# A change to a kernel

A Trainium2 kernel in Tile for eight cores. Each change is traced through the code before it is run; then its result is given, and at the end why.

## The inputs

From the reference program:

~~~python
D_MODEL = 1024
BATCH = 1
SEQ = 256
DEPTH = 2
MEM_LEN = 256
HEAD_DIM = 64
EPS = 1e-6
A_WIDTH = D_MODEL // 2
A_HEADS = A_WIDTH // HEAD_DIM
MOBA_BLOCK = 256
MOBA_TOPK = 3
MOBA_QCHUNK = 64
B_HEADS = 4
B_VW = D_MODEL // 4
B_DV = B_VW // B_HEADS
B_DK = B_DV // 2
B_KW = B_HEADS * B_DK
GATE_RANK = 16
GATE_TEMP = 16.0
GLA_CHUNK = 64
M_WIDTH = D_MODEL // 4
M_HEADS = 4
M_DH = M_WIDTH // M_HEADS
IN_SPLITS = (A_WIDTH, A_WIDTH, A_WIDTH, A_WIDTH,
             B_KW, B_KW, B_VW, B_VW, GATE_RANK,
             M_WIDTH, M_WIDTH)
IN_PROJ = sum(IN_SPLITS)
kernel_name = "hymba_moba_gla_mem_hybrid"
_drawn_inputs = setup_float32
def setup_float32(seed: int = 0) -> dict:
    key = jax.random.key(0)
    ks = jax.random.split(key, 16)
    f32 = jnp.float32
    def gain(k, shape):
        return 1.0 + 0.02 * jax.random.normal(k, shape, f32)
    return {
        "x": jax.random.normal(ks[0], (BATCH, SEQ, D_MODEL), f32),
        "mem": jax.random.normal(ks[1], (BATCH, MEM_LEN, D_MODEL), f32),
        "g_pre": gain(ks[2], (DEPTH, D_MODEL)),
        "w_in": jax.random.normal(ks[3], (DEPTH, D_MODEL, IN_PROJ), f32) * D_MODEL ** -0.5,
        "g_q_moba": gain(ks[4], (DEPTH, HEAD_DIM)),
        "g_k_moba": gain(ks[5], (DEPTH, HEAD_DIM)),
        "w_gate_up": jax.random.normal(ks[6], (DEPTH, GATE_RANK, B_KW), f32) * GATE_RANK ** -0.5,
        "b_gate_up": 0.1 * jax.random.normal(ks[7], (DEPTH, B_KW), f32),
        "g_gla_out": gain(ks[8], (DEPTH, B_DV)),
        "g_mem": gain(ks[9], (DEPTH, D_MODEL)),
        "w_mem_kv": jax.random.normal(ks[10], (DEPTH, D_MODEL, 2 * M_WIDTH), f32) * D_MODEL ** -0.5,
        "g_q_mem": gain(ks[11], (DEPTH, M_DH)),
        "g_k_mem": gain(ks[12], (DEPTH, M_DH)),
        "w_out": jax.random.normal(ks[13], (DEPTH, D_MODEL, D_MODEL), f32) * (D_MODEL * 2 * DEPTH) ** -0.5,
    }
def setup_float32(seed=0):
    import zlib
    import numpy as np
    out = dict(_drawn_inputs(seed))
    spreads = {}
    factors = {'mem': 2.72,
     'g_pre': 5.843,
     'g_q_moba': 8.0,
     'g_k_moba': 8.0,
     'w_gate_up': 2.781,
     'b_gate_up': 6.282,
     'g_gla_out': 8.0,
     'g_mem': 8.0,
     'g_q_mem': 8.0,
     'g_k_mem': 8.0}
    for name, (base, spread) in spreads.items():
        noise = np.random.default_rng([zlib.crc32(name.encode()), seed]).standard_normal(out[name].shape)
        drawn = base * np.exp(spread * noise) if base else spread * noise
        out[name] = __import__('jax').numpy.asarray(drawn.astype(out[name].dtype))
    for name, factor in factors.items():
        out[name] = (out[name] * factor).astype(out[name].dtype)
    return out
def setup_inputs():
    return {k: jnp.asarray(v).astype(jnp.bfloat16) for k, v in setup_float32(0).items()}
~~~

## The kernel

This version passes the check below.

~~~python
import numpy as np
import ml_dtypes
import concourse.bass as bass
from concourse import mybir
BF = mybir.dt.bfloat16
F32 = mybir.dt.float32
FR = mybir.dt.float32r
AF = mybir.ActivationFunctionType
OP = mybir.AluOpType
AX = mybir.AxisListType
EPS = 1e-6
GROUPS = [list(range(8))]
def input_shard_spec():
    return {}
def _levels():
    t = np.arange(128)
    mats, masks = [], []
    for s in (64, 32, 16, 8, 4, 2, 1):
        ref = (t // (2 * s)) * 2 * s + s - 1
        lo, hi = np.minimum(ref, t), np.maximum(ref, t)
        mats.append((t[:, None] > lo[None, :]) & (t[:, None] <= hi[None, :]))
        same = (t[:, None] // (2 * s)) == (t[None, :] // (2 * s))
        masks.append(same & ((t % (2 * s)) < s)[:, None] & ((t % (2 * s)) >= s)[None, :])
    masks.append(np.eye(128, dtype=bool))
    mats.append(np.zeros((128, 128), bool))
    mats.append(t[:, None] <= t[None, :])
    mats.append(t[:, None] > t[None, :])
    mats = np.stack(mats, 1).astype(np.uint8)
    half = np.zeros((128, 4, 2, 64), np.uint8)
    for n, m in enumerate(masks):
        g, b = n % 4, n // 4
        if n == 0:
            half[:, g, b] = m[:, 64:128]
        else:
            half[0:64, g, b] = m[0:64, 0:64]
            half[64:128, g, b] = m[64:128, 64:128]
    return mats.reshape(128, 1280), half.reshape(128, 512)
def _consts():
    mats, masks = _levels()
    i = np.arange(256)
    bias = np.zeros((8, 128, 384), np.float32)
    for h in range(8):
        b = np.where(i[None, :] <= i[:, None], (2.0 ** -(h + 1)) * i[None, :], -1e30)
        bias[h, :, 0:128] = b[0:128, 0:128]
        bias[h, :, 128:384] = b[128:256, :]
    bf = lambda a: a.astype(ml_dtypes.bfloat16)
    return bf(np.eye(128)), np.concatenate([mats, masks], axis=1), bf(bias)
def kernel(tc, ins, outs):
    ET = mybir.EngineType
    with tc.manual_schedule(engines={ET.PE, ET.Activation, ET.DVE}):
        _kernel(tc, ins, outs)
def _kernel(tc, ins, outs):
    nc = tc.nc
    out = outs[0]
    ident_np, pack_np, bias_np = _consts()
    ident_d = nc.inline_tensor(ident_np, name="cident")
    pack_d = nc.inline_tensor(pack_np, name="cpack")
    bias_d = nc.inline_tensor(bias_np, name="cbias")
    with tc.sbuf_pool(name="sb", bufs=1) as pool, tc.psum_pool(name="pu", bufs=1) as pu, tc.psum_pool(name="pq", bufs=1) as pq, tc.psum_pool(name="pt", bufs=1) as pt, tc.psum_pool(name="pm", bufs=4) as pm:
        def T(name, shape, dt=F32):
            return pool.tile(shape, dt, name=name)
        def M(shape, dt=F32):
            return pm.tile(shape, dt, name="m")
        def PU():
            return pu.tile([128, 2, 512], F32, name="U")
        def PQ():
            return pq.tile([128, 256], F32, name="qk")
        def PT():
            return pt.tile([128, 512], F32, name="tok")
        hot = T("hot", [128, 512], BF)
        nc.vector.memset(hot[:], 0.0)
        def warm(n, ps=None):
            ps = M([128, 512]) if ps is None else ps
            for _ in range(n):
                nc.tensor.matmul(ps[:], lhsT=hot[:, 0:128], rhs=hot[:, 0 : ps.shape[1]], start=True, stop=True)
        hpe = nc.tensor.snap(nc.tensor.partition_id() % 2)
        warm(5)
        ident_bf = T("ident_bf", [128, 128], BF)
        identb = ident_bf[:]
        x_s = T("x_s", [128, 2, 1024], BF)
        vec = T("vec", [16, 128], BF)
        vecm = T("vecm", [16, 128], BF)
        nc.sync.dma_start(out=x_s[:, 0, :], in_=ins["x"][0, 0:128, :])
        nc.scalar.dma_start(out=ident_bf[:], in_=ident_d[:, :])
        nc.sync.dma_start(out=x_s[:, 1, :], in_=ins["x"][0, 128:256, :])
        nc.scalar.dma_start(out=vec[:], in_=ins["g_pre"].rearrange("l (k p) -> (l k) p", p=128))
        nc.scalar.preload_act_table_set("natural_log_exp_and_others")
        ps_ = nc.sync.partition_id()
        pv_ = nc.vector.partition_id()
        hv = nc.vector.snap(pv_ % 2)
        hgs = nc.sync.snap(ps_ // 2)
        hgp = nc.gpsimd.snap(nc.gpsimd.partition_id() // 2)
        wgu = T("wgu", [16, 2, 32], BF)
        bgu = T("bgu", [128, 2, 32], BF)
        ggla = T("ggla", [128, 2, 64], BF)
        vec2 = T("vec2", [8, 64], BF)
        nc.gpsimd.dma_start(out=wgu[:], in_=ins["w_gate_up"].rearrange("l r c -> r l c")[:, :, bass.ds(hgp * 32, 32)])
        nc.gpsimd.dma_start(out=bgu[:], in_=ins["b_gate_up"][:, bass.ds(hgp * 32, 32)].partition_broadcast(128))
        WC = 608
        ZC, VA, GA, VG, GG, GM, AQ, AK, BQ, BK, MQ = 0, 32, 96, 160, 224, 288, 352, 416, 480, 512, 544
        wb = [T(f"wb{l}", [128, 8, WC], BF) for l in range(2)]
        wr0 = T("wr0", [128, 8, WC], FR)
        mem_s = T("mem_s", [128, 2, 1024], BF)
        wm = [T(f"wm{l}", [128, 8, 128], BF) for l in range(2)]
        woA = [T(f"woA{l}", [128, 8, 128], BF) for l in range(2)]
        woG = [T(f"woG{l}", [128, 4, 128], BF) for l in range(2)]
        pack = T("pack", [128, 1792], mybir.dt.uint8)
        bias = T("bias", [128, 384], BF)
        x_o = T("x_o", [128, 2, 128], BF)
        def load_w(l, names):
            w = ins["w_in"][l].rearrange("(k p) c -> p k c", p=128)
            segs = {
                "rb": (ZC, None, 16), "bq": (BQ, 2048 + 32 * hgs, 32), "bk": (BK, 2176 + 32 * hgs, 32),
                "mq": (MQ, 2832 + 64 * hgs, 64), "aq": (AQ, 64 * ps_, 64), "ak": (AK, 512 + 64 * ps_, 64),
                "va": (VA, 1024 + 64 * ps_, 64), "vg": (VG, 2304 + 64 * hgs, 64),
                "ga": (GA, 1536 + 64 * ps_, 64), "gg": (GG, 2560 + 64 * hgs, 64), "gm": (GM, 3088 + 64 * hgs, 64),
            }
            for nm in names.split():
                dst, c, n = segs[nm]
                sl = slice(2816, 2832) if c is None else bass.ds(c, n)
                nc.sync.dma_start(out=wb[l][:, :, dst : dst + n], in_=w[:, :, sl])
        def load_m(l):
            wmd = ins["w_mem_kv"][l].rearrange("(k p) c -> p k c", p=128)
            nc.sync.dma_start(out=wm[l][:, :, 0:64], in_=wmd[:, :, bass.ds(hgs * 64, 64)])
            nc.sync.dma_start(out=wm[l][:, :, 64:128], in_=wmd[:, :, bass.ds(hgs * 64 + 256, 64)])
        def load_o(l):
            wod = ins["w_out"][l]
            cs = bass.ds(ps_ * 128, 128)
            a = wod[0:512, :].rearrange("(r p) c -> p r c", p=64)[:, :, cs]
            nc.sync.dma_start(out=woA[l][0:64, :, :], in_=a)
            nc.sync.dma_start(out=woG[l][0:64, :, :], in_=wod[512:768, :].rearrange("(h p) c -> p h c", p=64)[:, :, cs])
            nc.sync.dma_start(out=woG[l][64:128, :, :], in_=wod[768:1024, :].rearrange("(h p) c -> p h c", p=64)[:, :, cs])
        load_w(0, "rb")
        nc.sync.dma_start(out=pack[:], in_=pack_d[:, :])
        load_w(0, "bq bk mq aq ak")
        nc.sync.dma_start(out=mem_s[:], in_=ins["mem"][0].rearrange("(t p) c -> p t c", p=128))
        nc.sync.dma_start(out=vecm[:], in_=ins["g_mem"].rearrange("l (k p) -> (l k) p", p=128))
        for n, nm in enumerate(("g_q_moba", "g_k_moba", "g_q_mem", "g_k_mem")):
            nc.sync.dma_start(out=vec2[2 * n : 2 * n + 2, :], in_=ins[nm][:, :])
        load_m(0)
        nc.sync.dma_start(out=bias[:], in_=bias_d[bass.ds(ps_, 1), :, :].squeeze(0))
        load_w(0, "va ga vg gg gm")
        load_w(1, "rb")
        nc.sync.dma_start(out=ggla[:], in_=ins["g_gla_out"][:, :].partition_broadcast(128))
        nc.sync.dma_start(out=x_o[:], in_=ins["x"][0].rearrange("(t p) c -> p t c", p=128)[:, :, bass.ds(ps_ * 128, 128)])
        load_o(0)
        load_m(1)
        load_w(1, "aq ak bq bk mq vg gg gm")
        def dup_o(l):
            nc.gpsimd.tensor_copy(woA[l][64:128, :, :], woA[l][0:64, :, :])
        epst = T("epst", [128, 1])
        nc.vector.memset(epst[:], EPS)
        ones2 = T("ones2", [128, 2], FR)
        nc.vector.memset(ones2[:].bitcast(F32), 1.0)
        blk = T("blk", [128, 128], FR)
        nc.vector.memset(blk[:].bitcast(F32), 0.0)
        nc.vector.memset(blk[0:64, 0:64].bitcast(F32), 1.0 / 64)
        nc.vector.memset(blk[64:128, 64:128].bitcast(F32), 1.0 / 64)
        flag = T("flag", [128, 1])
        fl2 = T("fl2", [128, 2])
        nc.vector.memset(fl2[:, 0:1], 0.0)
        nc.vector.memset(fl2[:, 1:2], 1.0)
        nc.vector.tensor_copy(flag[:], fl2[:, bass.ds(hv, 1)])
        vOz = T("vOz", [128, 2, 64], FR)
        nc.vector.memset(vOz[:].bitcast(F32), 0.0)
        ident = T("ident", [128, 128])
        identr = T("identr", [128, 128], FR)
        sel = T("sel", [128, 2, 4, 32], FR)
        nc.vector.memset(sel[:].bitcast(F32), 0.0)
        nc.vector.tensor_copy(identr[:], identb)
        nc.gpsimd.tensor_copy(ident[:], identb)
        for a in range(2):
            p = slice(32 * a, 32 * a + 32)
            nc.vector.tensor_copy(sel[p, a], ident_bf[p, 32 * a : 32 * a + 32].unsqueeze(1).to_broadcast([32, 4, 32]))
        junk = T("junk", [128, 1024], BF)
        def sumsq_rows(src, ss, t):
            nc.scalar.activation(junk[:], src[:, t, :], AF.Square, accum_out=ss[:, t : t + 1])
        ss_x = T("ss_x", [128, 2])
        sumsq_rows(x_s, ss_x, 0)
        vT_ps = M([128, 16], BF)
        nc.tensor.transpose(vT_ps[:], vec[:], ident_bf[0:16, 0:16])
        vT = T("vT", [128, 16])
        nc.vector.tensor_copy(vT[:], vT_ps[:])
        gown = T("gown", [128, 1])
        nc.vector.tensor_copy(gown[:], vT[:, bass.ds(pv_ + 8, 1)])
        def transposes(src, k2):
            ps = M([128, 2, 256], BF)
            for kk in range(2):
                k = 2 * k2 + kk
                for t in range(2):
                    nc.tensor.transpose(ps[:, kk, t * 128 : t * 128 + 128], src[:, t, k * 128 : k * 128 + 128], identb)
            return ps
        def conv(eng, a, b):
            (eng.copy if eng is nc.scalar else eng.tensor_copy)(wr0[:, :, a:b], wb[0][:, :, a:b])
        hT0 = T("hT0", [128, 8, 256], FR)
        r_ps = pt.tile([16, 256], F32, name="tok")
        def rank_in(ks):
            for k in ks:
                nc.tensor.matmul(r_ps[:], lhsT=wr0[:, k, 0:16], rhs=hT0[:, k, :], start=(k == 0), stop=(k == 7))
        for k2 in range(4):
            ps = transposes(x_s, k2)
            k = 2 * k2
            nc.vector.tensor_scalar_mul(hT0[:, k, :], ps[:, 0, :], vT[:, k : k + 1])
            if k2 == 0:
                conv(nc.vector, 0, 16)
            if k2 < 3:
                nc.scalar.mul(hT0[:, k + 1, :], ps[:, 1, :], vT[:, k + 1 : k + 2])
            else:
                nc.vector.tensor_scalar_mul(hT0[:, k + 1, :], ps[:, 1, :], vT[:, k + 1 : k + 2])
        rank_in(range(8))
        sumsq_rows(x_s, ss_x, 1)
        wguf = T("wguf", [16, 32], FR)
        nc.vector.tensor_copy(wguf[:], wgu[:, 0, :])
        r0 = T("r0", [16, 256], FR)
        nc.vector.tensor_copy(r0[:], r_ps[:])
        def head_gains_mm():
            ps = pt.tile([128, 24], BF, name="tok")
            nc.tensor.transpose(ps[0:64, 0:8], vec2[:], ident_bf[0:8, 0:8])
            nc.tensor.transpose(ps[:, 8:24], vecm[:], ident_bf[0:16, 0:16])
            return ps[0:64, 0:8], ps[:, 8:24]
        def head_gains(v2_ps, vm_ps):
            vTm = T("vTm", [128, 16])
            nc.vector.tensor_copy(vTm[:], vm_ps)
            v2 = T("v2", [64, 8])
            nc.vector.tensor_copy(v2[:], v2_ps)
            gqk = T("gqk", [64, 4])
            for a in range(2):
                nc.vector.scalar_tensor_tensor(
                    out=gqk[:, 2 * a : 2 * a + 2], in0=v2[:, 4 * a : 4 * a + 2], scalar=0.125,
                    in1=v2[:, 4 * a + 2 : 4 * a + 4], op0=OP.mult, op1=OP.mult)
            return gqk, vTm
        def gate_weight_a(l, ps=None):
            ps = M([16, 8, 128], BF) if ps is None else ps
            for k in range(8):
                nc.tensor.transpose(ps[:, k, :], wb[l][:, k, 0:16], identb)
            return ps
        def gate_weight_c(l, ps):
            rbT = T(f"rbT{l}", [16, 8, 128], BF)
            for h in range(2):
                nc.vector.tensor_copy(rbT[:, 4 * h : 4 * h + 4, :], ps[:, 4 * h : 4 * h + 4, :])
            return rbT
        def gate_weight_b(l, rbT, ps):
            for k in range(8):
                nc.tensor.matmul(ps[:, k, :], lhsT=rbT[:, k, :], rhs=wgu[:, l, :], start=True, stop=True)
            nc.scalar.copy(wb[l][:, :, 0:32], ps[:])
        def row_scales(ss, name):
            lnv = T(name + "ln", [128, 2])
            rr = T(name, [128, 2, 4])
            nc.scalar.activation(lnv[:], ss[:], AF.Ln, bias=epst[:], scale=1.0 / 1024)
            nc.vector.tensor_scalar(out=rr[:, :, 2], in0=ss[:], scalar1=EPS / 1024, scalar2=EPS * EPS, op0=OP.mult, op1=OP.add)
            nc.scalar.activation(rr[:, :, 0], lnv[:], AF.Exp, scale=-0.5)
            nc.scalar.activation(rr[:, :, 1], lnv[:], AF.Exp, scale=-1.0)
            nc.vector.tensor_scalar_mul(rr[:, :, 3], rr[:, :, 2], 32.0)
            return rr
        memT = T("memT", [128, 8, 256], FR)
        ss_m = T("ss_m", [128, 2])
        mkT = [T(f"mkT{l}", [128, 256], FR) for l in range(2)]
        mv = [T(f"mv{l}", [128, 2, 64], FR) for l in range(2)]
        msq, mvT, mrk = [None] * 2, [None] * 2, [None] * 2
        wmr = [T(f"wmr{l}", [128, 8, 128], FR) for l in range(2)]
        def mem_weights(l, half, eng):
            eng.tensor_tensor(
                out=wmr[l][:, :, 64 * half : 64 * half + 64], in0=wm[l][:, :, 64 * half : 64 * half + 64],
                in1=vTm[:, 8 * l : 8 * l + 8].unsqueeze(2).to_broadcast([128, 8, 64]), op=OP.mult)
        def mem_mm(l, ps=None):
            ps = M([128, 256]) if ps is None else ps
            for k in range(8):
                nc.tensor.matmul(ps[:], lhsT=wmr[l][:, k, :], rhs=memT[:, k, :], start=(k == 0), stop=(k == 7))
            return ps
        def mem_norm_a(l, ps):
            msq[l] = T(f"msq{l}", [128, 256], FR)
            nc.scalar.activation(msq[l][:], ps[:], AF.Square)
        def mem_vT(l, ps):
            mvT[l] = T(f"mvT{l}", [64, 256])
            nc.scalar.copy(mvT[l][:], ps[64:128, :])
        def mem_norm_mm(l, ps=None):
            ps = M([128, 256]) if ps is None else ps
            for t in range(2):
                nc.tensor.matmul(ps[:, t * 128 : t * 128 + 128], lhsT=e2m[:, t, :], rhs=identr[:], start=(t == 0), stop=False)
            nc.tensor.matmul(ps[:], lhsT=blk[:], rhs=msq[l][:], start=False, stop=True)
            return ps
        def mem_norm_b(l, ps):
            mrk[l] = T(f"mrk{l}", [64, 256])
            nc.scalar.activation(mrk[l][:], ps[0:64, :], AF.Ln)
            nc.scalar.activation(mrk[l][:], mrk[l][:], AF.Exp, scale=-0.5)
        def mem_kT(l, ps):
            nc.vector.scalar_tensor_tensor(out=mkT[l][64:128, :], in0=ps[0:64, :], scalar=gqk[:, 2 + l : 3 + l], in1=mrk[l][:], op0=OP.mult, op1=OP.mult)
        def mem_v_mm(l):
            ps = M([128, 2, 64])
            for t in range(2):
                nc.tensor.transpose(ps[:, t, :], mvT[l][:, t * 128 : t * 128 + 128], ident[0:64, 0:64])
            return ps
        def mem_v(l, ps):
            nc.vector.tensor_tensor(out=mv[l][:], in0=ps[:], in1=rr_m[:, :, 0:1].to_broadcast([128, 2, 64]), op=OP.mult)
        def mm8(dst, lhs, rhs, start=True, stop=True, ks=range(8)):
            for k in ks:
                nc.tensor.matmul(dst, lhsT=lhs(k), rhs=rhs(k), start=start and k == 0, stop=stop and k == 7)
        def trn(dst, a, ks=range(8)):
            mm8(dst, lambda k: wr0[:, k, a : a + 128], lambda k: hT0[:, k, :], ks=ks)
        def tok(s, i, ks=range(8)):
            if s.l == 0:
                mm8(s.U[:, i, VA:AQ], lambda k: hT0[:, k, i * 128 : i * 128 + 128], lambda k: wr0[:, k, VA:AQ], ks=ks)
                return
            a, b = ((VA, GG), (VA, VG), (VG, AQ))[i]
            mm8(s.Us[i][:, 0 : b - a], lambda k: s.hk(i, k), lambda k: s.w[:, k, a:b], ks=ks)
        class Layer:
            pass
        def prep(l, ss):
            s = Layer()
            s.l = l
            s.n = lambda a: f"{a}_{l}"
            n = s.n
            s.rr = row_scales(ss, n("rr"))
            s.e2b = T(n("e2b"), [128, 2, 128], FR)
            if l:
                nc.gpsimd.tensor_copy(s.e2b[:], s.rr[:, :, 2:3].to_broadcast([128, 2, 128]))
            if l == 0:
                prep_own(s)
            return s
        def prep_own(s):
            n = s.n
            s.ro = T(n("ro"), [128, 4])
            nc.vector.tensor_copy(s.ro[:], s.rr[:, bass.ds(hv, 1), :].squeeze(1))
            s.f0 = T(n("f0"), [128, 1])
            nc.vector.tensor_tensor(out=s.f0[:], in0=s.rr[:, 0, 1:2], in1=flag[:], op=OP.mult)
        def gate_exp(s):
            l, n = s.l, s.n
            zt = T(n("zt"), [128, 2, 32])
            for t in range(2):
                nc.vector.scalar_tensor_tensor(out=zt[:, t, :], in0=s.z[:, t, 0:32], scalar=s.rr[:, t, 0:1], in1=bgu[:, l, :], op0=OP.mult, op1=OP.add)
            za = T(n("za"), [128, 2, 32])
            nc.vector.scalar_tensor_tensor(out=za[:], in0=zt[:], scalar=-1.0, in1=zt[:], op0=OP.mult, op1=OP.min)
            nc.scalar.activation(za[:], za[:], AF.Exp)
            nc.scalar.activation(za[:], za[:], AF.Ln, bias=1.0)
            s.zt, s.za = zt, za
        def gate_in(s):
            s.z = M([128, 2, 32])
            for t in range(2):
                nc.tensor.matmul(s.z[:, t, :], lhsT=r0[:, t * 128 : t * 128 + 128], rhs=wguf[:], start=True, stop=True)
        def gate_la(s):
            n = s.n
            s.la = T(n("la"), [128, 32], FR)
            nc.vector.scalar_tensor_tensor(out=s.la[:], in0=s.zt[:, bass.ds(hv, 1), :].squeeze(1), scalar=0.0,
                                           in1=s.za[:, bass.ds(hv, 1), :].squeeze(1), op0=OP.min, op1=OP.subtract)
            s.la0 = T(n("la0"), [128, 32], FR)
            nc.vector.scalar_tensor_tensor(out=s.la0[:], in0=s.zt[:, 0, :], scalar=0.0, in1=s.za[:, 0, :], op0=OP.min, op1=OP.subtract)
        def decay_mm(s):
            s.E = M([128, 4, 128])
            for b in range(2):
                for g in range(4):
                    nc.tensor.matmul(s.E[32 * g : 32 * g + 32, b, :], lhsT=s.la[:], rhs=mats[:, 4 * b + g, :], start=True, stop=True)
            nc.tensor.matmul(s.E[0:32, 2, :], lhsT=s.la[:], rhs=mats[:, 8, :], start=True, stop=True)
            nc.tensor.matmul(s.E[0:32, 3, :], lhsT=s.la0[:], rhs=mats[:, 9, :], start=True, stop=True)
        def head_sq(s):
            s.sq = T(s.n("sq"), [128, 256], FR)
            nc.scalar.activation(s.sq[:], s.QK[:], AF.Square)
        def head_ss(s):
            s.ss_ps = M([128, 256])
            for t in range(2):
                nc.tensor.matmul(s.ss_ps[:, t * 128 : t * 128 + 128], lhsT=s.e2b[:, t, :], rhs=identr[:], start=(t == 0), stop=False)
            nc.tensor.matmul(s.ss_ps[:], lhsT=blk[:], rhs=s.sq[:], start=False, stop=True)
        def head_rs(s):
            s.rq = T(s.n("rq"), [128, 256])
            nc.scalar.activation(s.rq[:], s.ss_ps[:], AF.Ln)
            nc.scalar.activation(s.rq[:], s.rq[:], AF.Exp, scale=-0.5)
        def head_qk(s):
            s.qT = T(s.n("qT"), [64, 256], FR)
            s.kT = T(s.n("kT"), [64, 256], FR)
            nc.vector.scalar_tensor_tensor(out=s.qT[:], in0=s.QK[0:64, :], scalar=gqk[:, s.l : s.l + 1], in1=s.rq[0:64, :], op0=OP.mult, op1=OP.mult)
            nc.vector.tensor_tensor(out=s.kT[:], in0=s.QK[64:128, :], in1=s.rq[64:128, :], op=OP.mult)
        def own_evac(s):
            s.uo = T(s.n("uo"), [128, 128], FR)
            s.k0 = T(s.n("k0"), [32, 128])
            if s.l:
                nc.vector.tensor_copy(s.uo[:], s.UK[:, 0:128])
                nc.vector.tensor_copy(s.k0[:], s.UK[32:64, 128:256])
            else:
                nc.vector.tensor_copy(s.uo[:], s.UK[:, bass.ds(hv * 128, 128)])
                nc.vector.tensor_copy(s.k0[:], s.UK[32:64, 0:128])
        def rep_mm(s):
            s.rep = M([128, 2, 128])
            for a in range(2):
                nc.tensor.matmul(s.rep[:, a, :], lhsT=sel[0:64, a].rearrange("p g d -> p (g d)"), rhs=s.uo[0:64, :], start=True, stop=True)
        def mem_init(s):
            n = s.n
            s.P = [T(n(f"P{i}"), [128, w], BF) for i, w in enumerate((128, 256, 256))]
            s.nm = [T(n(f"nm{i}"), [128, 1]) for i in range(3)]
            s.Z = [T(n(f"Z{i}"), [128, 1]) for i in range(3)]
            s.rz = [T(n(f"rz{i}"), [128, 1]) for i in range(3)]
            s.sqm = T(n("sqm"), [128, 128], FR)
            s.rqm = T(n("rqm"), [128, 1])
            s.PTA = T(n("PTA"), [128, 3, 128], FR)
            s.PTM = T(n("PTM"), [128, 2, 128], FR)
            s.oAs = T(n("oAs"), [128, 2, 64], BF)
            s.oGM = T(n("oGM"), [128, 2, 64], BF)
        def mem_sq(s):
            nc.scalar.activation(s.sqm[64:128, :], s.uo[64:128, :], AF.Square)
        def mem_logits(s):
            if not hasattr(s, "SM"):
                s.SM = M([128, 264])
            nc.tensor.matmul(s.SM[:, 0:256], lhsT=s.uo[64:128, :], rhs=mkT[s.l][64:128, :], start=True, stop=True)
        def mem_ss(s):
            nc.tensor.matmul(s.SM[:, 256:258], lhsT=s.sqm[64:128, :], rhs=ones2[64:128, :], start=True, stop=True)
        def mem_max(s):
            nc.vector.tensor_reduce(out=s.nm[2][:], in_=s.SM[:, 0:256], op=OP.max, axis=AX.X, negate=True)
        def mem_rs(s):
            nc.scalar.activation(s.rqm[:], s.SM[:, 256:257], AF.Ln, bias=s.ro[:, 2:3], scale=1.0 / 64)
            nc.scalar.activation(s.rqm[:], s.rqm[:], AF.Exp, scale=-0.5)
        def mem_nm(s):
            nc.vector.tensor_tensor(out=s.nm[2][:], in0=s.nm[2][:], in1=s.rqm[:], op=OP.mult)
        def mem_exp(s):
            nc.scalar.activation(s.P[2][:], s.SM[:, 0:256], AF.Exp, scale=s.rqm[:], bias=s.nm[2][:], accum_out=s.Z[2][:])
        def decay_exp(s):
            s.X = T(s.n("X"), [128, 2, 128])
            nc.scalar.activation(s.X[:], s.E[:, 0:2, :], AF.Exp, scale=1.0 / 16)
        def decay_exp_c(s):
            s.Xc = T(s.n("Xc"), [32, 2, 128])
            nc.scalar.activation(s.Xc[:], s.E[0:32, 2:4, :], AF.Exp, scale=1.0 / 16)
        def decay_qk(s, which=(0, 1)):
            n = s.n
            if 0 in which:
                s.Fq = T(n("Fq"), [128, 2, 128], FR)
                s.Fk = T(n("Fk"), [128, 2, 128], FR)
            for a in which:
                F = (s.Fq, s.Fk)[a]
                nc.vector.tensor_tensor(out=F[:], in0=s.X[:], in1=s.rep[:, a : a + 1, :].to_broadcast([128, 2, 128]), op=OP.mult)
        def decay_qk_c(s):
            n = s.n
            s.Fc = T(n("Fc"), [32, 2, 128], FR)
            nc.gpsimd.tensor_tensor(out=s.Fc[:, 0, :], in0=s.Xc[:, 0, :], in1=s.uo[0:32, :], op=OP.mult)
            nc.gpsimd.tensor_tensor(out=s.Fc[:, 1, :], in0=s.Xc[:, 1, :], in1=s.k0[:], op=OP.mult)
        def own_values(s):
            for h in range(2):
                p = slice(64 * h, 64 * h + 64)
                nc.vector.tensor_scalar_mul(vOz[p, h, :], s.vgo(p), s.ro[p, 1:2])
        def a_values(s):
            s.vA = T(s.n("vA"), [128, 2, 64], FR)
            if s.l == 0:
                nc.vector.tensor_tensor(out=s.vA[:], in0=s.va, in1=s.rr[:, :, 0:1].to_broadcast([128, 2, 64]), op=OP.mult)
                return
            for t in range(2):
                nc.vector.tensor_scalar_mul(s.vA[:, t, :], s.vas[t], s.rr[:, t, 0:1])
        def cross_values(s):
            s.v0 = T(s.n("v0"), [128, 64], FR)
            nc.vector.tensor_scalar_mul(s.v0[:], s.vg0, s.f0[:])
        def views(s):
            s.gt = T(s.n("gt"), [128, 4, 64])
            s.ge = T(s.n("ge"), [128, 4, 64])
            if s.l == 0:
                U = s.U = PU()
                s.va, s.ga, s.vg0 = U[:, :, VA:GA], [U[:, t, GA:VG] for t in range(2)], U[:, 0, VG:GG]
                s.vgo = lambda p: U[p, bass.ds(hv, 1), VG:GG].squeeze(1)
                s.ggm = U[:, bass.ds(hv, 1), GG:AQ].squeeze(1)
                return
            s.Us = [PT(), PQ(), None]
            s.vas, s.ga = [u[:, 0:64] for u in s.Us[:2]], [u[:, 64:128] for u in s.Us[:2]]
            s.vg0 = s.Us[0][:, 128:192]
        def own_view(s):
            s.Us[2] = M([128, 192])
            s.vgo = lambda p: s.Us[2][p, 0:64]
            s.ggm = s.Us[2][:, 64:192]
        def gates_in(s, i):
            if i < 2:
                nc.vector.tensor_scalar(out=s.gt[:, i, :], in0=s.ga[i], scalar1=s.rr[:, i, 0:1], scalar2=-80.0, op0=OP.mult, op1=OP.max)
            else:
                nc.vector.tensor_scalar(out=s.gt[:, 2:4, :].rearrange("p a b -> p (a b)"), in0=s.ggm,
                                        scalar1=s.ro[:, 0:1], scalar2=-80.0, op0=OP.mult, op1=OP.max)
        def gates_act(s, i, c=slice(0, 4)):
            if i == 0:
                nc.scalar.activation(s.ge[:, c, :], s.gt[:, c, :], AF.Exp, scale=-1.0)
                if c.stop == 4:
                    nc.gpsimd.tensor_tensor(out=s.gt[:, 2, :], in0=s.gt[:, 2, :], in1=ggla[:, s.l, :], op=OP.mult)
            elif i == 1:
                nc.scalar.activation(s.ge[:, c, :], s.ge[:, c, :], AF.Ln, bias=1.0)
            elif i == 2:
                nc.scalar.activation(s.ge[:, c, :], s.ge[:, c, :], AF.Exp, scale=-1.0)
            else:
                if c.stop == 4:
                    nc.gpsimd.tensor_tensor(out=s.gt[:, 2:4, :], in0=s.gt[:, 2:4, :], in1=s.ge[:, 2:4, :], op=OP.mult)
                if c.start == 0:
                    for t in range(2):
                        nc.vector.scalar_tensor_tensor(out=s.gt[:, t, :], in0=s.gt[:, t, :], scalar=s.rz[t][:], in1=s.ge[:, t, :], op0=OP.mult, op1=OP.mult)
        def a_bias(s):
            if not hasattr(s, "SA"):
                s.SA = M([128, 512])
            nc.tensor.matmul(s.SA[:, 0:128], lhsT=identb, rhs=bias[:, 0:128], start=True, stop=False)
            nc.tensor.matmul(s.SA[:, 128:384], lhsT=identb, rhs=bias[:, 128:384], start=False, stop=False)
        def a_logits(s):
            nc.tensor.matmul(s.SA[:, 0:128], lhsT=s.qT[:, 0:128], rhs=s.kT[:, 0:128], start=False, stop=False)
            nc.tensor.matmul(s.SA[:, 128:384], lhsT=s.qT[:, 128:256], rhs=s.kT[:], start=False, stop=True)
        def a_max(s, i):
            a, b = ((0, 128), (128, 384))[i]
            nc.vector.tensor_reduce(out=s.nm[i][:], in_=s.SA[:, a:b], op=OP.max, axis=AX.X, negate=True)
        def a_exp(s, i):
            a, b = ((0, 128), (128, 384))[i]
            nc.scalar.activation(s.P[i][:], s.SA[:, a:b], AF.Exp, bias=s.nm[i][:], accum_out=s.Z[i][:])
        def score_mm(s, gg):
            if gg and s.l == 0:
                att = [PT()[:, 0:128], PQ()[:, 0:128]]
            else:
                s.att = PU()
                att = [s.att[:, 0, 0:128], s.att[:, 1, 0:128]]
            if gg == 0:
                s.attm = T(s.n("attm"), [128, 4, 2, 64], FR)
            for b in range(2):
                for g2 in range(2):
                    g = 2 * gg + g2
                    p = slice(32 * g, 32 * g + 32)
                    if g == 0 and b == 0:
                        nc.tensor.matmul(att[0][:, 0:64], lhsT=s.Fk[p, 0, :], rhs=s.Fq[p, 0, 64:128], start=True, stop=True)
                        continue
                    for h in range(2):
                        c = slice(64 * h, 64 * h + 64)
                        nc.tensor.matmul(att[g2][c, 64 * b : 64 * b + 64], lhsT=s.Fk[p, b, c], rhs=s.Fq[p, b, c], start=True, stop=True)
            return att
        def score_mask(s, gg, att):
            if gg == 0 or s.l:
                nc.vector.tensor_tensor(
                    out=s.attm[:, 2 * gg : 2 * gg + 2].rearrange("p g b i -> p g (b i)"), in0=s.att[:, :, 0:128],
                    in1=masks[:, 2 * gg : 2 * gg + 2].rearrange("p g b i -> p g (b i)"), op=OP.mult)
                return
            for g2 in range(2):
                g = 2 * gg + g2
                nc.vector.tensor_tensor(
                    out=s.attm[:, g].rearrange("p b i -> p (b i)"), in0=att[g2],
                    in1=masks[:, g].rearrange("p b i -> p (b i)"), op=OP.mult)
        def score_cross(s):
            ps = M([128, 128])
            nc.tensor.matmul(ps[:], lhsT=s.Fc[:, 1, :], rhs=s.Fc[:, 0, :], start=True, stop=True)
            s.attc_ps = ps
        def score_cross_out(s):
            s.attc = T(s.n("attc"), [128, 128], FR)
            nc.scalar.copy(s.attc[:], s.attc_ps[:])
        def gla_pv(s):
            s.oG = M([128, 64])
            nc.tensor.matmul(s.oG[:], lhsT=s.attc[:], rhs=s.v0[:], start=True, stop=False)
            nc.tensor.matmul(s.oG[64:128, :], lhsT=s.attm[:, 0, 0, :], rhs=vOz[:, 0, :], start=False, stop=False)
            for g in range(4):
                for b in range(2):
                    if g == 0 and b == 0:
                        continue
                    for h in range(2):
                        c = slice(64 * h, 64 * h + 64)
                        nc.tensor.matmul(s.oG[c, :], lhsT=s.attm[:, g, b, :], rhs=vOz[:, h, :], start=False, stop=(g == 3 and b == 1))
        def gla_norm(s):
            n = s.n
            gsq = T(n("gsq"), [128, 64])
            gss = T(n("gss"), [128, 1])
            s.gr = T(n("gr"), [128, 1])
            s.gss = gss
            nc.scalar.activation(gsq[:], s.oG[:], AF.Square, accum_out=gss[:])
        def gla_norm_b(s):
            gss = s.gss
            nc.scalar.activation(gss[:], gss[:], AF.Ln, bias=s.ro[:, 3:4], scale=1.0 / 64)
            nc.scalar.activation(s.gr[:], gss[:], AF.Exp, scale=-0.5)
        def gla_out(s):
            nc.vector.scalar_tensor_tensor(out=s.oGM[:, 0, :], in0=s.oG[:], scalar=s.gr[:], in1=s.gt[:, 2, :], op0=OP.mult, op1=OP.mult)
        def m_pt(s):
            ps = M([128, 2, 128], BF)
            for i in range(2):
                nc.tensor.transpose(ps[:, i, :], s.P[2][:, 128 * i : 128 * i + 128], identb)
            s.PTMp = ps
        def m_pt_c(s):
            nc.scalar.copy(s.PTM[:], s.PTMp[:])
        def m_pv(s):
            oM = M([128, 64])
            for t in range(2):
                nc.tensor.matmul(oM[:], lhsT=s.PTM[:, t, :], rhs=mv[s.l][:, t, :], start=(t == 0), stop=(t == 1))
            s.oM = oM
        def m_out(s):
            nc.vector.scalar_tensor_tensor(out=s.oGM[:, 1, :], in0=s.oM[:], scalar=s.rz[2][:], in1=s.gt[:, 3, :], op0=OP.mult, op1=OP.mult)
        def recips(s, i):
            nc.vector.reciprocal(s.rz[i][:], s.Z[i][:])
        def a_pt(s, i):
            ps = M([128, i + 1, 128], BF)
            for j in range(i + 1):
                nc.tensor.transpose(ps[:, j, :], s.P[i][:, 128 * j : 128 * j + 128], identb)
            nc.vector.tensor_copy(s.PTA[:, i : 2 * i + 1, :], ps[:])
        def a_pt_all(s):
            ps = M([128, 3, 128], BF)
            for n, (i, j) in enumerate(((0, 0), (1, 0), (1, 1))):
                nc.tensor.transpose(ps[:, n, :], s.P[i][:, 128 * j : 128 * j + 128], identb)
            nc.vector.tensor_copy(s.PTA[:], ps[:])
        def a_pv(s):
            oA = M([128, 2, 64])
            nc.tensor.matmul(oA[:, 0, :], lhsT=s.PTA[:, 0, :], rhs=s.vA[:, 0, :], start=True, stop=True)
            nc.tensor.matmul(oA[:, 1, :], lhsT=s.PTA[:, 1, :], rhs=s.vA[:, 0, :], start=True, stop=False)
            nc.tensor.matmul(oA[:, 1, :], lhsT=s.PTA[:, 2, :], rhs=s.vA[:, 1, :], start=False, stop=True)
            s.oA = oA
        def a_out(s):
            nc.vector.tensor_tensor(out=s.oAs[:], in0=s.oA[:], in1=s.gt[:, 0:2, :], op=OP.mult)
        def send(s, src, name):
            ps = M([128, 128], BF)
            nc.tensor.transpose(ps[:], src[:].rearrange("p a b -> p (a b)"), identb)
            r = T(s.n(name), [128, 128], BF)
            nc.vector.tensor_copy(r[:], ps[:])
            return r
        def exchange(s):
            n = s.n
            gA = T(n("gA"), [128, 8, 128], BF)
            gG = T(n("gG"), [128, 8, 128], BF)
            with tc.collective(replica_groups=GROUPS, shared_outs=[gA[:], gG[:]], sems=2) as cc:
                s0, s1 = cc.sems
                def send_a():
                    sA = send(s, s.oAs, "sA")
                    return cc.remote_dma_broadcast_einops(gA[:], sA[:], remote_sem=s0, repeat="R p f -> S p R f")
                def send_g():
                    sG = send(s, s.oGM, "sG")
                    return cc.remote_dma_broadcast_einops(gG[:], sG[:], remote_sem=s1, repeat="R p f -> S p R f")
                a_out(s)
                m_out(s)
                i0 = send_a()
                warm(1)
                gla_out(s)
                i1 = send_g()
                during_e1(s.l)
                for q, n, g in ((s0, i0, gA), (s1, i1, gG)):
                    cc.wait_inc(q, n, acquire=[g[:]])
            return gA, gG
        x1 = T("x1", [128, 2, 128])
        xr = T("xr", [128, 2, 128])
        xTo = T("xTo", [128, 2, 128])
        xTg = T("xTg", [128, 2, 128])
        late = Layer()
        def during_e1(l):
            if l == 1:
                xr_ps = M([128, 2, 128])
                for t in range(2):
                    nc.tensor.transpose(xr_ps[:, t, :], x1[:, t, :], ident[:])
                nc.scalar.copy(xr[:], xr_ps[:])
                return
            nc.vector.tensor_scalar_mul(xTg[:], xTo[:], gown[:])
            rbT = gate_weight_c(1, late.rbp)
            late.mps = mem_mm(1, pq.tile([128, 256], F32, name="qk"))
            mem_norm_a(1, late.mps)
            gate_weight_b(1, rbT, pt.tile([128, 8, 32], F32, name="tok"))
            mem_vT(1, late.mps)
        mats = T("mats", [128, 10, 128], FR)
        conv(nc.gpsimd, BQ, MQ)
        conv(nc.gpsimd, MQ, WC)
        for h in range(2):
            nc.gpsimd.tensor_copy(mats[:, 5 * h : 5 * h + 5, :].rearrange("p a b -> p (a b)"), pack[:, 640 * h : 640 * h + 640])
        masks = pack[:, 1280:1792].rearrange("p (g b i) -> p g b i", g=4, b=2)
        s = prep(0, ss_x)
        mem_init(s)
        s.QK = PQ()
        s.UK = M([128, 256])
        trn(s.UK[:], BQ, range(4))
        gate_in(s)
        trn(s.UK[:], BQ, range(4, 8))
        conv(nc.vector, AQ, AK)
        conv(nc.scalar, AK, BQ)
        gate_exp(s)
        nc.vector.tensor_copy(s.e2b[:], s.rr[:, :, 2:3].to_broadcast([128, 2, 128]))
        gate_la(s)
        own_evac(s)
        sumsq_rows(mem_s, ss_m, 0)
        trn(s.QK[:], AQ)
        mTp = [transposes(mem_s, 0)]
        decay_mm(s)
        head_sq(s)
        rep_mm(s)
        head_ss(s)
        gains = head_gains_mm()
        decay_exp(s)
        head_rs(s)
        nc.vector.tensor_copy(memT[:, 0:2, :], mTp[0][:])
        decay_qk(s)
        gqk, vTm = head_gains(*gains)
        mem_weights(0, 1, nc.gpsimd)
        mem_weights(0, 0, nc.vector)
        decay_exp_c(s)
        mTp.append(transposes(mem_s, 1))
        nc.scalar.copy(memT[:, 2:4, :], mTp[1][:])
        mem_sq(s)
        conv(nc.gpsimd, VA, GA)
        decay_qk_c(s)
        conv(nc.gpsimd, GA, VG)
        conv(nc.gpsimd, VG, GG)
        mTp.append(transposes(mem_s, 2))
        head_qk(s)
        nc.vector.tensor_copy(memT[:, 4:6, :], mTp[2][:])
        mTp.append(transposes(mem_s, 3))
        nc.scalar.copy(memT[:, 6:8, :], mTp[3][:])
        sumsq_rows(mem_s, ss_m, 1)
        warm(1, PT())
        at0 = score_mm(s, 0)
        a_bias(s)
        a_logits(s)
        warm(1, PT())
        mps = mem_mm(0)
        score_mask(s, 0, at0)
        a_max(s, 0)
        a_max(s, 1)
        rr_m = row_scales(ss_m, "rr_m")
        e2m = T("e2m", [128, 2, 128], FR)
        nc.vector.tensor_copy(e2m[:], rr_m[:, :, 2:3].to_broadcast([128, 2, 128]))
        conv(nc.vector, GM, AQ)
        conv(nc.vector, GG, GM)
        a_exp(s, 0)
        mem_norm_a(0, mps)
        a_exp(s, 1)
        mem_vT(0, mps)
        score_cross(s)
        score_cross_out(s)
        at1 = score_mm(s, 1)
        xT_ps = M([128, 256], BF)
        for t in range(2):
            nc.tensor.transpose(xT_ps[:, t * 128 : t * 128 + 128], x_o[:, t, :], identb)
        score_mask(s, 1, at1)
        views(s)
        nps = mem_norm_mm(0)
        mem_norm_b(0, nps)
        a_pt_all(s)
        tok(s, 0)
        mem_kT(0, mps)
        tok(s, 1, range(2))
        mem_logits(s)
        mem_ss(s)
        tok(s, 1, range(2, 8))
        mvp = mem_v_mm(0)
        nc.vector.tensor_copy(xTo[:].rearrange("p t c -> p (t c)"), xT_ps[:])
        mem_weights(1, 0, nc.gpsimd)
        mem_weights(1, 1, nc.gpsimd)
        mem_max(s)
        mem_rs(s)
        mem_nm(s)
        mem_exp(s)
        own_g, a_g = slice(2, 4), slice(0, 2)
        m_pt(s)
        late.rbp = gate_weight_a(1, pt.tile([16, 8, 128], BF, name="tok"))
        warm(2, PQ())
        for i in range(3):
            gates_in(s, i)
        gates_act(s, 0)
        m_pt_c(s)
        own_values(s)
        cross_values(s)
        a_values(s)
        mem_v(0, mvp)
        gla_pv(s)
        a_pv(s)
        for i in range(3):
            recips(s, i)
        gates_act(s, 1)
        gates_act(s, 2)
        m_pv(s)
        warm(2, PQ())
        gates_act(s, 3)
        dup_o(0)
        gla_norm(s)
        gla_norm_b(s)
        gA, gG = exchange(s)
        def out_proj(l, gA, gG, swap):
            px = [M([128, 128]) for _ in range(2)]
            mm = lambda o, a, b, **kw: nc.tensor.matmul(o, lhsT=(b if swap else a), rhs=(a if swap else b), **kw)
            for r in range(8):
                for t in range(2):
                    p = slice(64 * t, 64 * t + 64)
                    mm(px[t][:], woA[l][p, r, :], gA[p, r, :], start=(r == 0), stop=False)
            for t in range(2):
                for h in range(4):
                    mm(px[t][:], woG[l][:, h, :], gG[:, 2 * h + t, :], start=False, stop=(h == 3))
            return px
        px = out_proj(0, gA, gG, False)
        hs = T("hs", [128, 2, 2, 128], BF)
        hd = T("hd", [128, 2, 128])
        hT1 = [T(f"hT1{a}", [128, 2, 8, 128], BF) for a in "hl"]
        x1q = T("x1q", [128, 2, 128], FR)
        ssp = T("ssp", [128, 2])
        ssg = T("ssg", [128, 8, 2])
        hdst = [hT1[a][:, t, :, :] for a in range(2) for t in range(2)]
        with tc.collective(replica_groups=GROUPS, shared_outs=hdst + [ssg[:]], sems=5) as cc:
            inc = []
            def part(a, t, add):
                nc.vector.scalar_tensor_tensor(out=hs[:, a, t, :], in0=px[t][:], scalar=gown[:], in1=add, op0=OP.mult, op1=OP.add)
                inc.append(cc.remote_dma_broadcast_einops(hdst[2 * a + t], hs[:, a, t, :], remote_sem=cc.sems[2 * a + t], repeat="R p f -> S p R f"))
            for t in range(2):
                part(0, t, xTg[:, t, :])
                nc.gpsimd.tensor_tensor(out=hd[:, t, :], in0=xTg[:, t, :], in1=hs[:, 0, t, :], op=OP.subtract)
            warm(2, PU()[:, 0, :])
            nps = mem_norm_mm(1, pt.tile([128, 256], F32, name="tok"))
            mem_norm_b(1, nps)
            for t in range(2):
                nc.vector.tensor_tensor(out=x1[:, t, :], in0=px[t][:], in1=xTo[:, t, :], op=OP.add)
            nc.scalar.activation(x1q[:], x1[:], AF.Square)
            mvp = mem_v_mm(1)
            warm(3, PU()[:, 0, :])
            pss = M([128, 2, 2])
            for t in range(2):
                nc.tensor.matmul(pss[:, t, :], lhsT=x1q[:, t, :], rhs=ones2[:], start=True, stop=True)
            nc.scalar.copy(ssp[:], pss[:, :, 0])
            i2 = cc.remote_dma_broadcast_einops(ssg[:], ssp[:], remote_sem=cc.sems[4], repeat="R p f -> S p R f")
            for t in range(2):
                part(1, t, hd[:, t, :])
            mem_kT(1, late.mps)
            mem_v(1, mvp)
            warm(1)
            for n in (0, 1):
                cc.wait_inc(cc.sems[n], inc[n], acquire=[hdst[n]])
            cc.wait_inc(cc.sems[4], i2, acquire=[ssg[:]])
            for n in (2, 3):
                cc.wait_inc(cc.sems[n], inc[n], acquire=[hdst[n]])
        for ap in (wb[1][:, 0, VA : VA + 1], wb[1][:, 0, GA : GA + 1], woA[1][0:64, 0, 0:1], woG[1][:, 0, 0:1]):
            nc.vector.memset(ap, 0.0)
        load_w(1, "va ga")
        load_o(1)
        dup_o(1)
        w1 = wb[1]
        z, QK = M([128, 2, 32]), PQ()
        own = lambda a: (lambda k: hT1[a][:, bass.ds(hpe, 1), k, :].squeeze(1))
        for t in range(2):
            mm8(z[:, t, :], lambda k: hT1[0][:, t, k, :], lambda k: w1[:, k, 0:32])
        qk = QK[:].rearrange("p (t c) -> p t c", t=2)
        wqk = lambda k: w1[:, k, AQ:BQ]
        wuk = lambda k: w1[:, k, BQ:WC]
        mm8(qk, wqk, lambda k: hT1[0][:, :, k, :], stop=False)
        ss1 = T("ss1", [128, 2])
        nc.vector.tensor_reduce(out=ss1[:], in_=ssg[:].rearrange("p r t -> p t r"), op=OP.add, axis=AX.X)
        s = prep(1, ss1)
        s.QK, s.z, s.w = QK, z, w1
        own1 = own(0)
        s.hk = lambda i, k: own1(k) if i == 2 else hT1[0][:, i, k, :]
        mem_init(s)
        s.UK = M([128, 256])
        mm8(s.UK[:, 0:128], wuk, own(0))
        mm8(s.UK[32:64, 128:256], lambda k: w1[:, k, BK:MQ], lambda k: hT1[0][:, 0, k, :])
        gate_exp(s)
        prep_own(s)
        gate_la(s)
        own_evac(s)
        mm8(qk, wqk, lambda k: hT1[1][:, :, k, :], start=False)
        head_sq(s)
        decay_mm(s)
        decay_exp(s)
        head_ss(s)
        head_rs(s)
        rep_mm(s)
        decay_exp_c(s)
        UL = M([128, 128])
        mm8(UL[:], wuk, own(1))
        views(s)
        own_view(s)
        tok(s, 2)
        decay_qk(s, (0,))
        decay_qk_c(s)
        head_qk(s)
        decay_qk(s, (1,))
        nc.vector.tensor_tensor(out=s.uo[64:128, :], in0=UL[64:128, :], in1=s.uo[64:128, :], op=OP.add)
        mem_sq(s)
        a_bias(s)
        a_logits(s)
        at0 = score_mm(s, 0)
        mem_logits(s)
        mem_ss(s)
        score_cross(s)
        score_cross_out(s)
        a_max(s, 0)
        a_max(s, 1)
        a_exp(s, 0)
        a_exp(s, 1)
        score_mask(s, 0, at0)
        mem_max(s)
        mem_rs(s)
        tok(s, 1)
        at1 = score_mm(s, 1)
        gates_in(s, 2)
        own_values(s)
        score_mask(s, 1, at1)
        mem_nm(s)
        mem_exp(s)
        tok(s, 0, range(3))
        a_pt(s, 0)
        a_pt(s, 1)
        tok(s, 0, range(3, 8))
        m_pt(s)
        m_pt_c(s)
        cross_values(s)
        gates_in(s, 0)
        gates_in(s, 1)
        for i in range(3):
            recips(s, i)
        gates_act(s, 0, a_g)
        gates_act(s, 0, own_g)
        gla_pv(s)
        a_values(s)
        gates_act(s, 1, a_g)
        gates_act(s, 1, own_g)
        gates_act(s, 2, a_g)
        gla_norm(s)
        gates_act(s, 2, own_g)
        gates_act(s, 3, own_g)
        gla_norm_b(s)
        a_pv(s)
        m_pv(s)
        gates_act(s, 3, a_g)
        warm(2)
        gA, gG = exchange(s)
        po = out_proj(1, gA, gG, True)
        ob = [T(f"ob{t}", [128, 128], BF) for t in range(2)]
        fin = [T(f"fin{t}", [128, 8, 128], BF) for t in range(2)]
        with tc.collective(replica_groups=GROUPS, shared_outs=[fin[0][:], fin[1][:]], sems=2) as cc:
            inc = []
            for t in range(2):
                nc.vector.tensor_tensor(out=ob[t][:], in0=po[t][:], in1=xr[:, t, :], op=OP.add)
                inc.append(cc.remote_dma_broadcast_einops(fin[t][:], ob[t][:], remote_sem=cc.sems[t], repeat="R p f -> S p R f"))
            for t in range(2):
                cc.wait_inc(cc.sems[t], inc[t], acquire=[fin[t][:]])
        for t in range(2):
            eng = nc.sync if t == 0 else nc.scalar
            eng.dma_start(out=out[0, t * 128 : t * 128 + 128, :], in_=fin[t][:].rearrange("p r c -> p (r c)"))
~~~

## The check

Each version is built for the chip and then run in the instruction-level simulator with its race detector on. The run must end, and the outputs must be finite and agree with the reference within bounds. A version can fail by a data race, a semaphore race, a deadlock, NaN or inf, wrong values, a read of memory that it has not written, or a refusal by the build. The simulator fills memory that was never written with NaN and refuses most reads of bytes that still belong to an earlier tile. Tile gives a tile its slot at its first write; tiles of one tag take their slots in the order in which the code first writes them, while other ready work may be reordered; a deadlock over slots is found when the kernel is built.

## Change 1, to the kernel above

~~~diff
--- before.py
+++ after.py
@@ -128,6 +128,8 @@
             cs = bass.ds(ps_ * 128, 128)
             a = wod[0:512, :].rearrange("(r p) c -> p r c", p=64)[:, :, cs]
             nc.sync.dma_start(out=woA[l][0:64, :, :], in_=a)
+            if l:
+                nc.sync.dma_start(out=woA[l][64:128, :, :], in_=a)
             nc.sync.dma_start(out=woG[l][0:64, :, :], in_=wod[512:768, :].rearrange("(h p) c -> p h c", p=64)[:, :, cs])
             nc.sync.dma_start(out=woG[l][64:128, :, :], in_=wod[768:1024, :].rearrange("(h p) c -> p h c", p=64)[:, :, cs])
         load_w(0, "rb")
@@ -263,13 +265,13 @@
                 out=wmr[l][:, :, 64 * half : 64 * half + 64], in0=wm[l][:, :, 64 * half : 64 * half + 64],
                 in1=vTm[:, 8 * l : 8 * l + 8].unsqueeze(2).to_broadcast([128, 8, 64]), op=OP.mult)
         def mem_mm(l, ps=None):
-            ps = M([128, 256]) if ps is None else ps
+            ps = M([128, 256])[:] if ps is None else ps
             for k in range(8):
-                nc.tensor.matmul(ps[:], lhsT=wmr[l][:, k, :], rhs=memT[:, k, :], start=(k == 0), stop=(k == 7))
+                nc.tensor.matmul(ps, lhsT=wmr[l][:, k, :], rhs=memT[:, k, :], start=(k == 0), stop=(k == 7))
             return ps
         def mem_norm_a(l, ps):
             msq[l] = T(f"msq{l}", [128, 256], FR)
-            nc.scalar.activation(msq[l][:], ps[:], AF.Square)
+            nc.scalar.activation(msq[l][:], ps, AF.Square)
         def mem_vT(l, ps):
             mvT[l] = T(f"mvT{l}", [64, 256])
             nc.scalar.copy(mvT[l][:], ps[64:128, :])
@@ -608,9 +610,14 @@
                     sG = send(s, s.oGM, "sG")
                     return cc.remote_dma_broadcast_einops(gG[:], sG[:], remote_sem=s1, repeat="R p f -> S p R f")
                 a_out(s)
-                m_out(s)
+                if s.l:
+                    m_out(s)
                 i0 = send_a()
-                warm(1)
+                if s.l == 0:
+                    m_out(s)
+                    late.rbp = gate_weight_a(1, pt.tile([16, 8, 128], BF, name="tok"))
+                else:
+                    warm(1)
                 gla_out(s)
                 i1 = send_g()
                 during_e1(s.l)
@@ -631,9 +638,10 @@
                 return
             nc.vector.tensor_scalar_mul(xTg[:], xTo[:], gown[:])
             rbT = gate_weight_c(1, late.rbp)
-            late.mps = mem_mm(1, pq.tile([128, 256], F32, name="qk"))
+            late.U = PU()
+            late.mps = mem_mm(1, late.U[:, 0, 0:256])
             mem_norm_a(1, late.mps)
-            gate_weight_b(1, rbT, pt.tile([128, 8, 32], F32, name="tok"))
+            late.rbT = rbT
             mem_vT(1, late.mps)
         mats = T("mats", [128, 10, 128], FR)
         conv(nc.gpsimd, BQ, MQ)
@@ -728,18 +736,17 @@
         mem_exp(s)
         own_g, a_g = slice(2, 4), slice(0, 2)
         m_pt(s)
-        late.rbp = gate_weight_a(1, pt.tile([16, 8, 128], BF, name="tok"))
-        warm(2, PQ())
+        warm(1, PQ())
         for i in range(3):
             gates_in(s, i)
         gates_act(s, 0)
         m_pt_c(s)
+        a_values(s)
+        cross_values(s)
         own_values(s)
-        cross_values(s)
-        a_values(s)
         mem_v(0, mvp)
+        a_pv(s)
         gla_pv(s)
-        a_pv(s)
         for i in range(3):
             recips(s, i)
         gates_act(s, 1)
@@ -778,17 +785,17 @@
             for t in range(2):
                 part(0, t, xTg[:, t, :])
                 nc.gpsimd.tensor_tensor(out=hd[:, t, :], in0=xTg[:, t, :], in1=hs[:, 0, t, :], op=OP.subtract)
-            warm(2, PU()[:, 0, :])
-            nps = mem_norm_mm(1, pt.tile([128, 256], F32, name="tok"))
-            mem_norm_b(1, nps)
+            gate_weight_b(1, late.rbT, pt.tile([128, 8, 32], F32, name="tok"))
+            warm(2, late.U[:, 1, :])
+            nps = mem_norm_mm(1, late.U[:, 1, 0:256])
+            mvp = mem_v_mm(1)
             for t in range(2):
                 nc.vector.tensor_tensor(out=x1[:, t, :], in0=px[t][:], in1=xTo[:, t, :], op=OP.add)
             nc.scalar.activation(x1q[:], x1[:], AF.Square)
-            mvp = mem_v_mm(1)
-            warm(3, PU()[:, 0, :])
             pss = M([128, 2, 2])
             for t in range(2):
                 nc.tensor.matmul(pss[:, t, :], lhsT=x1q[:, t, :], rhs=ones2[:], start=True, stop=True)
+            mem_norm_b(1, nps)
             nc.scalar.copy(ssp[:], pss[:, :, 0])
             i2 = cc.remote_dma_broadcast_einops(ssg[:], ssp[:], remote_sem=cc.sems[4], repeat="R p f -> S p R f")
             for t in range(2):
@@ -801,11 +808,10 @@
             cc.wait_inc(cc.sems[4], i2, acquire=[ssg[:]])
             for n in (2, 3):
                 cc.wait_inc(cc.sems[n], inc[n], acquire=[hdst[n]])
-        for ap in (wb[1][:, 0, VA : VA + 1], wb[1][:, 0, GA : GA + 1], woA[1][0:64, 0, 0:1], woG[1][:, 0, 0:1]):
+        for ap in (wb[1][:, 0, VA : VA + 1], wb[1][:, 0, GA : GA + 1], woA[1][:, 0, 0:1], woG[1][:, 0, 0:1]):
             nc.vector.memset(ap, 0.0)
         load_w(1, "va ga")
         load_o(1)
-        dup_o(1)
         w1 = wb[1]
         z, QK = M([128, 2, 32]), PQ()
         own = lambda a: (lambda k: hT1[a][:, bass.ds(hpe, 1), k, :].squeeze(1))
~~~

### Trace

1. The hunks, in order.
   - `load_o`: for `l` = 1, a second DMA of `a` into `woA[1][64:128]`.
   - `mem_mm` and `mem_norm_a`: `ps` becomes an access pattern; tag "m" or the buffer passed in.
   - `exchange`: layer 0 moves `m_out` after `send_a`, and `gate_weight_a` (tag "tok") replaces a `warm(1)` (tag "m"). Layer 1 keeps its order.
   - `during_e1`: `late.U = PU()` (tag "U", two banks) replaces a "qk" tile; `gate_weight_b` leaves.
   - Layer 0 body: `gate_weight_a` leaves, one warm matmul fewer on "qk", the value builders are reordered, and `a_pv` goes before `gla_pv` (tag "m").
   - Second collective: `gate_weight_b` enters on "tok". The warm and norm matmuls go to bank 1 of `late.U`, `mem_v_mm(1)` moves up, `warm(3, ...)` goes, and `mem_norm_b` moves below `pss`.
   - After it: the memset covers `woA[1][:, 0, 0:1]`, and `dup_o(1)` goes.

2. `woA[1]`. Who writes partitions 64 to 127 now? `out_proj(1, ...)` reads `woA[l][p, r, :]` with `p` = 64..127 at `t` = 1. The new line `nc.sync.dma_start(out=woA[l][64:128, :, :], in_=a)` writes all eight `r` and 128 columns from the same `a` as the lower half: 64 partitions on both sides. The widened memset touches column 0 of `r` = 0 on all 128 partitions, and both DMAs overlap it, so both follow it by a write-after-write edge. Had the memset landed after the DMA it would zero a weight, but it is written first. For layer 0 `if l:` is false and `dup_o(0)` remains. `load_o(1)` is called once. Closed.

3. `mem_mm` operands. For `l` = 0, `ps` is `M([128, 256])[:]`; later uses are `matmul(ps, ...)`, `activation(..., ps, ...)`, `ps[64:128, :]` in `mem_vT` and `ps[0:64, :]` in `mem_kT`. All take or slice an access pattern, as `score_mm` does when it slices `att[0]`. For `l` = 1 it is `late.U[:, 0, 0:256]`, 1 KiB within one bank, shape [128, 256]. The eight matmuls start at `k` = 0 and stop at `k` = 7. Closed.

4. Layer 0 values. DVE now issues `a_values`, `cross_values`, `own_values`, `mem_v`. Their inputs (`s.U`, `rr`, `ro`, `f0`, `mvp`) are produced by earlier PE, ACT or DVE work, and their outputs `vA`, `v0`, `vOz`, `mv` do not overlap. `a_pv` needs `PTA` (from `a_pt_all`) and `vA`; `gla_pv` needs `attc`, `attm`, `v0`, `vOz`. Nothing in `a_pv` waits for `gla_pv`. Within `oA`, the third matmul accumulates onto `oA[:, 1, :]` after its own `start=True`; this group is complete before anything else in that bank. Closed.

5. Tag "m" through layer 0, four slots. First writes in order: `a_pt_all`, `SM`, `mvp`, `PTMp`, then `oA`, `oG`, `oM`, then the `send_a` tile. The last readers of the first four are the `PTA` copy, `mem_exp`, `mem_v` and `m_pt_c`; all stand ahead of `exchange` on DVE or ACT, and none needs `oA` or anything later. At `send_a`, `oA`, `oG` and `oM` may be live, which leaves one slot.
   Question: can moving `m_out` later hold a slot that `send_a` needs, with DVE stuck on the `sA` copy ahead of `m_out`? Three live tiles plus the `send_a` tile is four, so no; the fourth slot's earlier reader precedes `a_out`. The `send_g` tile then takes the slot of `oA` (released by `a_out`) or another freed one. The removed `warm(1)` had asked for a slot between them, so demand falls.

6. `oGM`. `m_out` writes `s.oGM[:, 1, :]` and `gla_out` writes `s.oGM[:, 0, :]`; `send_g` transposes both and comes after both. `send_a` reads only `oAs`, written by `a_out`. Layer 1 issues `m_out` before `send_a`. The counts `i0`, `i1` and their semaphores are unchanged.

7. `late.rbp` and tag "tok". The tile is [16, 8, 128] bf16, 2,048 bytes per partition, one bank. Its predecessor is the `PT()` of `score_mm(s, 1)`, read by `score_mask(s, 1, at1)` on DVE long before. `late.rbp` is set in `exchange` before `during_e1(s.l)` calls `gate_weight_c(1, late.rbp)`. It reads `wb[1][:, k, 0:16]`, loaded by `load_w(1, "rb")`; `gate_weight_b` overwrites columns 0..31 later by an ACT copy, which depends through `rbT` on these transposes. `late.rbT` is set in the layer 0 `during_e1` and used in the second collective; layer 1 returns early and touches neither.

8. Tag "U", one slot. `late.U` is first written by `mem_mm(1)` on PE. The previous tile is layer 0's `s.U`, whose last readers are `gates_in`, `a_values`, `own_values` and `cross_values`, all DVE before `exchange`. PE waits for them and they need no later PE work. The next "U" tile is `score_mm(s, 0)` in layer 1. It waits for the last reader of `late.U`, `mem_kT(1, late.mps)` on DVE, and for `mem_norm_b` on ACT, both written in the second collective. The dropped `PU()` calls have no readers left behind. No cycle.

9. Bank 1 of `late.U`. `warm(2, late.U[:, 1, :])` writes 512 columns, and `mem_norm_mm` writes columns 0..255. Do the warm products leak into the norm? Its first matmul has `start=True`. The Trainium skill's PSUM page says such a matmul clears the bits of the whole 2 KiB bank over the written quadrants; here M = 128, so all four. Columns 128..255 at `t` = 1 then overwrite, and the `blk` matmul adds on all 256. Bank 0 still holds `late.mps`, and the clear is confined to the bank of the output. The data for `mem_kT` survive.

10. Bank collision. The same page makes simultaneous access to one bank and quadrant by two engines an error. ACT reads bank 0 in `mem_norm_a` and `mem_vT`, DVE in `mem_kT`; PE writes bank 1, and ACT reads that in `mem_norm_b`. Bank 0 readers follow the `mem_mm` writes by data, and the two engines' reads of bank 0 are same-bank accesses within one tensor, which Tile serializes. `mem_kT` also needs `mrk[1]` from ACT, issued after `mem_vT`.

11. Second collective order. PE: `out_proj`, `gate_weight_b`, warm, `mem_norm_mm`, `mem_v_mm(1)`, `pss`, `warm(1)`. ACT: the copy into `wb[1][:, :, 0:32]`, `x1q`, `mem_norm_b`, `ssp`. DVE: `part(0)` twice, `x1`, `part(1)` twice, `mem_kT`, `mem_v`. `pss` waits on `x1q`, which waits on `x1`, which waits on `px`; `mem_norm_b` waits on PE work ahead of `pss`; `ssp` waits on `pss`. No arrow returns. `mvT[1]`, `msq[1]` and `e2m` are all written earlier.
   Tag "m": `px[0]`, `px[1]`, `mvp`, `pss` fill four. `warm(1)` needs `pss` or a `px` freed; `ssp` or `part(1)` frees one, neither waiting on `warm(1)`.
   Tag "tok": [128, 8, 32] fp32 is 1 KiB; its predecessor `late.rbp` is read by `gate_weight_c`, already issued, and its own reader is the ACT copy. Layer 1's `PT()` follows.

12. Layer 1 readers of moved results. `z` reads `w1[:, k, 0:32]` after the ACT copy, a tracked read-after-write on PE. `mem_logits` reads `mkT[1]`, and `m_pv` reads `mv[1]`. `QK = PQ()` now follows the unread warm "qk" tile instead of `late.mps`, which only eases it.

13. Weighing. No fault found. The riskiest new access is the shared two-bank `late.U`, where `mem_kT` reads bank 0 after a `start=True` group in bank 1; the bank-wide limit of the clear and `late.U[:, 1, 0:256]` close it. Second is the tag "m" count in `exchange`, closed by three live tiles plus one. The forecast is a pass.

Verdict before the run: it passes the check (chance of passing: 93 in 100).

### Result

The version passed the check.

## Why change 1 passed

A near version deadlocked:

~~~text
concourse.bass_interp.DeadlockException: Deadlock detected!
Tile U_716 (needed by I-717, InstMatmult from kernel.py::75) is waiting for a slot of tag 'U' (without tag= or offset=, a tile's tag is its name) of pool 'pu' (bufs=1); all of that tag's slots are held by U_706.
If the tiles on a line above must be live at the same time, raise bufs= for their tag or give some of them another tag.
Core 0, ins I-719, InstMatmult from kernel.py::795 deadlocked waiting for instruction I-717, InstMatmult from kernel.py::75 to start in instruction I-719
[cut]
~~~

From that version to this one (the hunks that bear on the fault; 4 others are left out):

~~~diff
--- before.py
+++ after.py
@@ -637,5 +639,6 @@
             nc.vector.tensor_scalar_mul(xTg[:], xTo[:], gown[:])
             rbT = gate_weight_c(1, late.rbp)
-            late.mps = mem_mm(1, pq.tile([128, 256], F32, name="qk"))
+            late.U = PU()
+            late.mps = mem_mm(1, late.U[:, 0, 0:256])
             mem_norm_a(1, late.mps)
             late.rbT = rbT
@@ -784,16 +787,15 @@
                 nc.gpsimd.tensor_tensor(out=hd[:, t, :], in0=xTg[:, t, :], in1=hs[:, 0, t, :], op=OP.subtract)
             gate_weight_b(1, late.rbT, pt.tile([128, 8, 32], F32, name="tok"))
-            warm(2, PU()[:, 0, :])
-            nps = mem_norm_mm(1, PU()[:, 1, 0:256])
+            warm(2, late.U[:, 1, :])
+            nps = mem_norm_mm(1, late.U[:, 1, 0:256])
             mvp = mem_v_mm(1)
             for t in range(2):
                 nc.vector.tensor_tensor(out=x1[:, t, :], in0=px[t][:], in1=xTo[:, t, :], op=OP.add)
             nc.scalar.activation(x1q[:], x1[:], AF.Square)
-            warm(1, PU()[:, 0, :])
             pss = M([128, 2, 2])
             for t in range(2):
                 nc.tensor.matmul(pss[:, t, :], lhsT=x1q[:, t, :], rhs=ones2[:], start=True, stop=True)
+            mem_norm_b(1, nps)
             nc.scalar.copy(ssp[:], pss[:, :, 0])
-            mem_norm_b(1, nps)
             i2 = cc.remote_dma_broadcast_einops(ssg[:], ssp[:], remote_sem=cc.sems[4], repeat="R p f -> S p R f")
             for t in range(2):
~~~

The easiest place to break is tag `U`, which has one slot, in the second collective. PE, ACT and DVE keep program order under `tc.manual_schedule`.

In the near version the norm product sat in its own tile, `mem_norm_mm(1, PU()[:, 1, 0:256])`. A further `warm(1, PU()[:, 0, :])` then needed that slot on PE, ahead of `pss`. The norm's reader, `mem_norm_b(1, nps)`, came on ACT after `nc.scalar.copy(ssp[:], pss[:, :, 0])`. So the warm matmul waited for the norm reader, that reader for the `ssp` copy, the copy for `pss`, and `pss` for the warm matmul.

The message matches: U_716 for I-717 finds the slot held by U_706, and I-719 waits for I-717. Line 75 is the matmul inside `warm`, and line 795 of the near version, counted from its hunk header, is the `pss` matmul. So U_716 is the tile of `warm(1, PU()[:, 0, :])`, and U_706 is the `U` tile written before it, the norm tile.

Here `late.U = PU()` serves the `mem_mm` product, the warm matmuls and the norm. No other `U` tile is requested before layer 1's `score_mm(s, 0)`, and `mem_norm_b` stands before the `ssp` copy. Either edit alone should break the cycle (not run).

In the original kernel the norm used tag `tok` and `mem_norm_b` followed at once, so its `warm(3, PU()[:, 0, :])` waited on no reader. The message shows the one slot still held; that a tile keeps its slot until its last accessor is done is Tile's release rule.

On a chip. No chip run of this version is shown, and a pass in the simulator leaves that open.

The trace in hindsight. The forecast was right. Steps 8 and 11 decided it: step 8 found the readers of the single `U` slot and the next request for it, and step 11 ordered PE, ACT and DVE and found "No arrow returns". The pass settles the doubts about the `m` count in `exchange`, the bank-wide clear in `late.U` and the added DMA that replaces `dup_o(1)`, as far as the simulator goes. Step 10 rests on Tile serializing same-bank accesses of two engines; no printed line shows the semaphores.

To carry over. When PSUM scratch moves to a tag with one slot, list each tile's last reader and check, on in-order engines, that it is not queued behind work that follows the tag's next first write. One tile with separate banks removes that next request.
